# A change to a kernel

A Trainium2 kernel in raw Bass. Each change is traced through the code before it is run; then its result is given, and at the end why.

## The inputs

From the reference program:

~~~python
D_MODEL = 1024
BATCH = 1
SEQ = 2048
DEPTH = 1
GRID_W = 64
CTX_LEN = 256
N_HEADS = 8
N_KV_HEADS = 2
HEAD_DIM = 64
WINDOW = 128
BLOCK = 128
ROPE_BASE = 10000.0
M_HEADS = 4
M_DIM = 128
CHUNK = 128
CONV_W = 3
ATT_WIDTH = N_HEADS * HEAD_DIM
KV_WIDTH = N_KV_HEADS * HEAD_DIM
M_WIDTH = M_HEADS * M_DIM
MIX_WIDTH = ATT_WIDTH + M_WIDTH
IN_SPLITS = (ATT_WIDTH, KV_WIDTH, KV_WIDTH, M_WIDTH, M_WIDTH, M_WIDTH, M_WIDTH, 4 * M_HEADS)
IN_COLS = sum(IN_SPLITS)
N_EXPERTS = 16
EXPERT_FF = 512
CAPACITY = 2
EPS = 1e-6
NEG = -1e30
f32 = jnp.float32
D_MIX = D_MODEL
ATTN_HEADS = 4
QK_NOPE_DIM = 128
QK_ROPE_DIM = 64
QK_HEAD_DIM = QK_NOPE_DIM + QK_ROPE_DIM
V_HEAD_DIM = 128
ATTN_WIDTH = ATTN_HEADS * V_HEAD_DIM
Q_LORA_RANK = 256
KV_LORA_RANK = 128
ROPE_THETA = 10000.0
Q_BLOCK = 128
LRU_WIDTH = D_MIX - ATTN_WIDTH
LRU_HEADS = 4
LRU_BLOCK = LRU_WIDTH // LRU_HEADS
CONV_WIDTH = 4
LRU_C = 8.0
IN_PROJ_WIDTH = Q_LORA_RANK + KV_LORA_RANK + QK_ROPE_DIM + 2 * LRU_WIDTH
def setup_inputs(seed=0):
    out = dict(first_inputs(seed))
    for name, value in second_inputs(seed + 1).items():
        if name != "x":
            out[name + "_2"] = value
    return out
def setup_inputs(seed=0):
    import zlib
    import numpy as np
    out = dict(_drawn_inputs(seed))
    spreads = {}
    factors = {'norm1_w': 5.118,
     'norm2_w': 6.051,
     'q_norm_w': 8.0,
     'k_norm_w': 8.0,
     'sink': 8.0,
     'mlstm_norm_w': 5.51,
     'norm1_g_2': 3.895,
     'q_a_norm_2': 8.0,
     'kv_a_norm_2': 11.626,
     'q_norm_2': 8.0,
     'k_norm_2': 8.0,
     'lru_ba_2': 64.0,
     'lru_bx_2': 48.728,
     'attn_out_norm_2': 31.2,
     'lru_out_norm_2': 28.024,
     'b_router_group_2': 38.792,
     'b_router_expert_2': 45.272,
     'conv_b_2': 8.0,
     'norm2_g_2': 8.0}
    for name, (base, spread) in spreads.items():
        noise = np.random.default_rng([zlib.crc32(name.encode()), seed]).standard_normal(out[name].shape)
        drawn = base * np.exp(spread * noise) if base else spread * noise
        out[name] = __import__('jax').numpy.asarray(drawn.astype(out[name].dtype))
    for name, factor in factors.items():
        out[name] = (out[name] * factor).astype(out[name].dtype)
    return out
~~~

## The kernel

This version passes the check below. Parts that the changes do not touch are left out, as marked.

~~~python
from contextlib import ExitStack
import concourse.bass as bass
import numpy as np
from concourse import mybir
F32 = mybir.dt.float32
BF16 = mybir.dt.bfloat16
I32 = mybir.dt.int32
U32 = mybir.dt.uint32
ALU = mybir.AluOpType
ACT = mybir.ActivationFunctionType
AX = mybir.AxisListType.X
P = 128
D = 1024
KD = D // P
SEQ = 2048
CTX = 256
ROWS = CTX + SEQ
EPS = 1e-6
NEG = -1e30
BANK = 512
HEADS, KV_HEADS, HEAD = 8, 2, 64
# ... lines 22 to 24 left out
FM_COLS = 1024
TM1 = [(0, 512), (512, 256), (1792, 512), (2304, 272), (2576, 256)]
TM1_W = sum(n for _, n in TM1)
EXPERTS1, FF1, CAP = 16, 512, 256
# ... lines 29 to 35 stand in the diff
    def __init__(self, engine, sem, turn=0, per=0, first=0):
        self.engine, self.sem, self.base, self.n = engine, sem, turn * per + first, 0
    def done(self, ins):
        ins.then_inc(self.sem, 1)
        self.n += 1
        self.engine.wait_ge(self.sem, self.base + self.n)
# ... lines 42 to 51 left out
    def sb(self, name, shape, dt=F32):
        return self.stack.enter_context(self.nc.sbuf_tensor(f"{self.name}_{name}", shape, dt))
    def ps(self, name, shape, dt=F32):
        return self.stack.enter_context(self.nc.psum_tensor(f"{self.name}_{name}", shape, dt))
    def sem(self, name):
        self.sems.append(self.nc.alloc_semaphore(f"{self.name}_{name}"))
        return self.sems[-1]
    def block(self):
        return self.stack.enter_context(self.nc.Block())
def constants(nc, K):
# ... lines 62 to 66 left out
    filled, cut = nc.alloc_semaphore("const_filled"), nc.alloc_semaphore("const_cut")
    with nc.Block() as block:
        @block.gpsimd
        def _(pool):
# ... lines 71 to 74 left out
            pool.affine_select(out=K["ident"][:, :], in_=K["ident"][:, :], compare_op=ALU.not_equal, fill=1.0,
                               base=0, pattern=[[-1, P]], channel_multiplier=1).then_inc(cut, 1)
            pool.affine_select(out=K["tri_le"][:, :], in_=K["tri_le"][:, :], compare_op=ALU.is_ge, fill=0.0,
                               base=0, pattern=[[1, P]], channel_multiplier=-1).then_inc(cut, 1)
            pool.affine_select(out=K["tri_ge"][:, :], in_=K["tri_ge"][:, :], compare_op=ALU.is_ge, fill=0.0,
                               base=0, pattern=[[-1, P]], channel_multiplier=1).then_inc(cut, 1)
            pool.wait_ge(cut, 3)
class Modulation:
# ... lines 83 to 87 left out
    QUAD = P // ACROSS
# ... lines 89 to 92 left out
    def __init__(self, nc, s, results, K, vectors, w_mod, b_mod, norm1, norm2, rows_out, banks, turning_banks):
        NV = len(vectors)
        self.s, self.K, self.NV, self.vectors, self.rows_out = s, K, NV, vectors, rows_out
# ... lines 96 to 106 left out
        self.made, self.added, self.turned = s.sem("mod_made"), s.sem("mod_added"), s.sem("mod_turned")
        self.columns_ready, self.stored = s.sem("mod_columns_ready"), s.sem("mod_stored")
# ... lines 109 to 129 left out
    def product(self, pe, g, ks):
# ... lines 131 to 136 left out
        for k in ks:
            for j in range(self.ACROSS):
                mm = pe.matmul(self.banks[g % len(self.banks)][j * self.QUAD:(j + 1) * self.QUAD, :], self.c[:, k, :],
                               self.w[:, (g * self.ACROSS + j) % self.BUFS, k, :], start=(k == 0), stop=(k == KD - 1),
                               tile_position=(0, j * self.QUAD))
# ... lines 142 to 168 left out
    def put(self, sp):
        sp.wait_ge(self.added, self.TURNS)
        out = self.rows_out.rearrange("(a g j c) -> a j g c", a=1, j=self.ACROSS, c=BANK)
        for j in range(self.ACROSS):
            sp.dma_start(out[:, j, :, :], self.row[j * self.QUAD:j * self.QUAD + 1, :, :]).then_inc(self.stored, 16)
        sp.wait_ge(self.stored, 16 * self.ACROSS)
# ... lines 175 to 206 left out
def first_projection(nc, K, groups, w_in, rope, q_norm, k_norm, taps, tm_out, qT_out, kT_out, conv_out, tm_k, gate_rows):
# ... lines 208 to 212 left out
    U, NB = NF + NT, 3
    L = G + 2
    total = sum(g[1] for g in groups)
    with Stage(nc, "inp1") as s:
# ... lines 217 to 220 left out
        hT = s.sb("hT", [P, 2, KD, G])
# ... lines 222 to 235 left out
        psU = s.ps("psU", [P, NB, BANK])
# ... lines 237 to 246 left out
        (dch, rooted, x_scaled, turned, hT_ready, unit, fm_kept, tm_kept,
         w_ready, squared, summed, q_rooted, qch, rotated, q_turned, q_kept, q_stored,
         zeroed, edged, cch, conved, silued, scaled, y_stored, k_turned, k_kept, k_stored, gated, passed) = (s.sem(n) for n in names)
# ... lines 250 to 254 left out
        def late(g, by=1):
            return not isinstance(g, int) or g >= by
# ... lines 257 to 301 left out
        def _(dve):
# ... lines 303 to 370 left out
            def body(g, par, following):
# ... lines 372 to 377 left out
                for j in range(TB):
# ... lines 379 to 381 left out
                    for c, (lo, n) in enumerate(tm_chunks):
                        u = NF + j * NC + c
                        dve.wait_ge(unit, g * U + u + 1)
                        dve.tensor_copy(tm[:, j, at:at + n], psU[:, u % NB, 0:n]).then_inc(tm_kept, 1)
# ... lines 386 to 389 left out
                    dve.tensor_copy(gate_rows[:, bass.ds(g * TB + j, 1), :], tm[:, j, TM1_W - 16:TM1_W].unsqueeze(1)).then_inc(gated, 1)
# ... lines 391 to 403 left out
        def _(act):
# ... lines 405 to 408 left out
            def evacuate(g, par, i, xs, A, B):
                for j in range(TB):
                    for h in range(2):
# ... lines 412 to 416 left out
                        ins.then_inc(hT_ready, 1)
# ... lines 418 to 422 left out
            def q_keep(b):
                if late(b):
                    act.wait_ge(q_stored, b * 48)
                for j in range(TB):
                    act.wait_ge(q_turned, b * 3 + (j + 1))
                    act.activation(oT[:, j, :, :], psX[:, :].rearrange("p (g t) -> p g t", g=4), ACT.Copy).then_inc(q_kept, 1)
                act.wait_ge(q_turned, b * 3 + 3)
                act.activation(okT[:, :, :], psX[:, 0:TB * P].rearrange("p (j t) -> p j t", j=TB), ACT.Copy).then_inc(q_kept, 1)
            def gate_conv(b):
# ... lines 432 to 434 left out
                act.activation(y[:, 0:4, :], y[:, 0:4, :], ACT.Copy, scale=D2 ** -0.5).then_inc(scaled, 1)
            def k_keep(b, j):
# ... lines 437 to 439 left out
                act.activation(kt[:, j, :, :], psX[:, :].rearrange("p (h d) -> p h d", h=4), ACT.Copy).then_inc(k_kept, 1)
            def body(g, par, following):
# ... lines 442 to 445 left out
                for u in range(NF):
                    act.wait_ge(unit, g * U + u + 1)
                    act.activation(fm[:, par, u, 1:1 + G], psU[:, u % NB, 0:G], ACT.Copy).then_inc(fm_kept, 1)
# ... lines 449 to 470 left out
        def _(pe):
            def turn(g, par, i, xs, A, B):
                for j in range(TB):
                    pe.wait_ge(x_scaled, g * TB + j + 1)
                    for h in range(2):
                        if late(g):
                            pe.wait_ge(hT_ready, g * TB * 2 - TB * 2 + 2 * j + h + 1)
# ... lines 478 to 505 left out
            def body(g, par, following):
                pe.wait_ge(hT_ready, g * TB * 2 + TB * 2)
# ... lines 508 to 547 left out
        def _(pool):
            pool.memset(fm[:, :, :, :], 0.0).then_inc(zeroed, 1)
            def put_k(b):
                pool.wait_ge(k_kept, b * TB + TB)
                pool.sem_inc(passed, 1)
                pool.dma_start(kv[:, bass.ds(b * TB, TB), :], kt[:, :, :, :].rearrange("p j h d -> p j (h d)")).then_inc(k_stored, 16)
            def put_q(b):
                for j in range(TB):
                    pool.wait_ge(q_kept, b * 3 + (j + 1))
                    pool.sem_inc(passed, 1)
                    pool.dma_start(qv[:, :, bass.ds(b * G + j * P, P)], oT[:, j, :, :]).then_inc(q_stored, 16)
                pool.wait_ge(q_kept, b * 3 + 3)
                pool.sem_inc(passed, 1)
                pool.dma_start(kT_out[:, bass.ds(b * G, G)], okT[:, :, :].rearrange("p j t -> p (j t)")).then_inc(q_stored, 16)
            def put_y(b):
                pool.wait_ge(scaled, b + 1)
                pool.sem_inc(passed, 1)
# ... lines 565 to 588 left out
def window_attention(nc, K, tm1, qT, kT, sink, att_out):
    NBLK = SEQ // P
    SPAN = 3 * P
    KEYS = SPAN + CTX
    V0 = ATT_W + KV_W
    with Stage(nc, "att") as s:
# ... lines 595 to 615 left out
        shifted, sink_exped, done = s.sem("shifted"), s.sem("sink_exped"), s.sem("done")
        stored = [s.sem(f"stored{j}") for j in range(2)]
# ... lines 618 to 639 left out
        def _(sp):
# ... lines 641 to 643 left out
            def body(i, j, kind, first):
# ... lines 645 to 650 left out
                for kv in range(KV_HEADS):
                    rows = slice(kv * HEAD, (kv + 1) * HEAD)
# ... lines 653 to 657 left out
        def _(pool):
# ... lines 659 to 662 left out
            pool.affine_select(out=mv, in_=mv, compare_op=ALU.is_ge, fill=-NEG, base=0,
                               pattern=[[0, 3], [1, SPAN]], channel_multiplier=-1).then_inc(cut, 1)
            pool.wait_ge(cut, 1)
            pool.affine_select(out=mv, in_=mv, compare_op=ALU.is_ge, fill=-NEG, base=2 * P,
                               pattern=[[0, 3], [-1, SPAN]], channel_multiplier=1).then_inc(cut, 1)
# ... lines 668 to 782 left out
def gate_sums(nc, K, g, b_gates, out):
    NC = ROWS // P
    with Stage(nc, "gate") as s:
# ... lines 786 to 790 left out
        landed, dch, shrunk, exped, logged, summed, stored = (
# ... lines 792 to 835 left out
def mlstm(nc, K, fm, tm_k, tm1, gates, h_out):
# ... lines 837 to 840 left out
    with Stage(nc, "ml") as s:
# ... lines 842 to 849 left out
        G = s.sb("G", [P, 2, H, P])
# ... lines 851 to 867 left out
        stored = [s.sem(f"stored{x}") for x in range(2)]
# ... lines 869 to 893 left out
        def late(n, by):
            return not isinstance(n, int) or n >= by
# ... lines 896 to 1120 left out
def out_projection(nc, name, K, layer, att, h_dirs, mo_rows, lruT, norm_w, x_in, gate_row, w_out, scale2, shift2,
# ... lines 1122 to 1126 left out
    with Stage(nc, name) as s:
# ... lines 1128 to 1147 left out
        passed = s.sem("passed")
# ... lines 1149 to 1355 left out
def choose_rows(nc, K, logits, rows_out, gates_out, mod_results, mod_arrays):
    T, E = SEQ // P, EXPERTS1
    with Stage(nc, "choose") as s:
# ... lines 1359 to 1364 left out
        cnt = s.sb("cnt", [P, 3, E])
# ... lines 1366 to 1376 left out
        iota = s.sb("iota", [P, CAP], BF16)
# ... lines 1378 to 1543 left out
def experts(nc, name, K, units, J, FF, x_rows, table, wg, wu, wd, scale2, shift2, gates, gate_row, target, block_expert):
    FB = FF // P
    N = J * P
    scatter = block_expert is None
    WB = 2 if scatter else 4
    TURNS = units // WB
    with Stage(nc, name) as s:
# ... lines 1551 to 1554 left out
        xT = s.sb("xT", [P, 2, KD, N])
        sg = s.sb("sg", [P, 2, N])
        hT = s.sb("hT", [P, FB, N])
        y = s.sb("y", [P, 2, J, D])
        at = s.sb("at", [P, 2, J], I32)
        at_out = s.sb("at_out", [P, 2, J], I32)
# ... lines 1561 to 1564 left out
        psD = s.ps("psD", [P, 4, BANK])
# ... lines 1566 to 1568 left out
        stored = [s.sem(f"stored{j}") for j in range(2)]
# ... lines 1570 to 1575 left out
        def half(i, j):
# ... lines 1577 to 1616 left out
        def _(pool):
            def gather(i, j):
# ... lines 1619 to 1624 left out
                for r in range(J):
                    pool.indirect_dma_start(out=xg[:, p, r, :], out_offset=None, in_=x_rows,
                                            in_offset=bass.IndirectOffsetOnAxis(ap=at[:, p, r:r + 1], axis=0)
# ... lines 1628 to 1741 left out
ROPE, NOPE, VD = 64, 128, 128
# ... lines 1743 to 1746 left out
def second_projection(nc, K, x_in, scale1, shift1, w_in, positions, pos_row, inv, q_a_norm, kv_a_norm, w_q_b, w_kv_b, q_norm, k_norm,
                      conv_w, conv_b, w_a, b_a, w_x, b_x, lam, lru_norm, T_out, v_out, lru_out):
    TB, G, TURNS = 2, 256, SEQ // 256
# ... lines 1750 to 1756 left out
    SLOTS = ["L0", "L1", "G0", "G1", "Q00", "Q01", "K00", "K01", "G2", "G3", "Q10", "Q11", "K10", "K11",
             "T00", "T01", "T02", "T10", "T11", "T12", "N"]
    NS, XB = len(SLOTS), 4
# ... lines 1760 to 1767 left out
    with Stage(nc, "inp2") as s:
# ... lines 1769 to 1772 left out
        hT = s.sb("hT", [P, 2, KD, G])
# ... lines 1774 to 1813 left out
        psU = s.ps("psU", [P, 2, BANK])
# ... lines 1815 to 1833 left out
        def late(g, by=1):
            return not isinstance(g, int) or g >= by
# ... lines 1836 to 1881 left out
        def _(dve):
# ... lines 1883 to 1974 left out
            def heads(b, j):
# ... lines 1976 to 2010 left out
                dve.sem_inc(rotated, 1)
# ... lines 2012 to 2022 left out
            def scan(b):
# ... lines 2024 to 2038 left out
                dve.sem_inc(multiplied, 1)
# ... lines 2040 to 2046 left out
            def body(g, par, follows):
# ... lines 2048 to 2063 left out
                for j in range(TB):
                    dve.wait_ge(unit, g * U + NP + j + 1)
                    dve.tensor_copy(tm[:, j, :], psU[:, j, 0:TM2_W]).then_inc(tm_kept, 1)
# ... lines 2067 to 2081 left out
        def _(act):
# ... lines 2083 to 2086 left out
            def evacuate(g, par, q):
# ... lines 2088 to 2092 left out
                ins.then_inc(hT_ready, 1)
# ... lines 2094 to 2105 left out
            def take_latents(b, j):
# ... lines 2107 to 2109 left out
                act.activation(lT[:, j, 2, :], bank(f"L{j}")[:, 2 * P:3 * P], ACT.Copy, scale=kvn[:, 0:1]).then_inc(slot_kept, 1)
# ... lines 2111 to 2116 left out
            def take_heads(b, j):
# ... lines 2118 to 2121 left out
                for c in range(2):
                    taken(b, f"Q{j}{c}")
                    act.activation(qs[:, j, c, :], bank(f"Q{j}{c}")[:, 0:2 * QK], ACT.Copy).then_inc(slot_kept, 1)
                for c in range(2):
# ... lines 2126 to 2128 left out
                    act.activation(v[:, j, 2 * c:2 * c + 2, :], src[:, :, NOPE:2 * NOPE], ACT.Copy).then_inc(slot_kept, 1)
                act.wait_ge(slot_kept, b * NS + slot_at[f"K{j}1"] + 1)
                act.sem_inc(v_ready, 1)
# ... lines 2132 to 2152 left out
            def keep_turned(b, j):
# ... lines 2154 to 2160 left out
                act.sem_inc(kept, 1)
            def norm_root(b):
# ... lines 2163 to 2167 left out
                act.sem_inc(slot_kept, 1)
# ... lines 2169 to 2240 left out
        def _(pe):
            def turn(g, q):
# ... lines 2243 to 2245 left out
                if late(g) or q >= 2:
                    pe.wait_ge(hT_ready, g * (2 * TB) + q - 1)
# ... lines 2248 to 2312 left out
            def body(g, par, follows):
                pe.wait_ge(hT_ready, g * (2 * TB) + 2 * TB)
# ... lines 2315 to 2347 left out
        def _(pool):
            pool.memset(fm[:, :, :, :], 0.0).then_inc(zeroed, 1)
            pool.memset(carried[:, :, :], 0.0).then_inc(zeroed, 1)
            def put_lru(b):
                pool.wait_ge(final, b * LB + LB)
                pool.sem_inc(passed, 1)
                pool.dma_start(lru_out.rearrange("(k p) t -> p k t", p=P)[:, :, bass.ds(b * G, G)], lo[:, :, :]).then_inc(lru_stored, 16)
            def put_v(b, j):
                pool.wait_ge(v_ready, b * TB + (j + 1))
                pool.sem_inc(passed, 1)
                pool.dma_start(v_out[bass.ds(b * G + j * P, P), :], v[:, j, :, :].rearrange("p h d -> p (h d)")).then_inc(v_stored[j], 16)
            def put_turned(b, j):
                pool.wait_ge(kept, b * TB + (j + 1))
                pool.sem_inc(passed, 1)
# ... lines 2362 to 2381 left out
def latent_attention(nc, K, T_in, v_in, out):
# ... lines 2383 to 2388 left out
    NB = 5
    with Stage(nc, "lata") as s:
# ... lines 2391 to 2406 left out
        (masked, scored, hidden, bounded, exped, turned, kept_long, kept_short,
         mixed, rch, o_ready, through, o_free, passed) = (s.sem(n) for n in names)
        landed = [s.sem(f"landed{j}") for j in range(2)]
        stored = [s.sem(f"stored{j}") for j in range(2)]
# ... lines 2411 to 2422 left out
        before = [sum(groups[n % 2:n:2]) for n in range(NT)]
# ... lines 2424 to 2426 left out
        def _(sp):
            def body(i, j, h):
                sp.wait_ge(through, h + 1)
                sp.sem_inc(passed, 1)
# ... lines 2431 to 2435 left out
                for half in range(2):
                    rows = slice(ROPE * half, ROPE * half + ROPE)
# ... lines 2438 to 2443 left out
        def _(pe):
            pe.sem_inc(turned, ONE)
            pe.sem_inc(mixed, ONE)
            def body(i, j, h):
                def scores(n):
                    at, W = span(n)
                    t = tile_of[n]
                    for c0 in range(0, W, 2 * BANK):
# ... lines 2452 to 2455 left out
                        for half, c, m in banks:
                            rows = slice(ROPE * half, ROPE * half + ROPE)
# ... lines 2458 to 2503 left out
        def _(dve):
            dve.sem_inc(kept_short, ONE)
            dve.sem_inc(o_ready, ONE)
# ... lines 2507 to 2533 left out
        def _(act):
            act.sem_inc(exped, ONE)
            act.sem_inc(kept_long, ONE)
            def body(i, j, h):
# ... lines 2538 to 2547 left out
                for n in range(NT):
                    if n % 2 == 0:
                        for g in range(groups[n]):
                            keep(n, g, h, act.wait_ge, lambda to, src: act.activation(to, src, ACT.Copy))
# ... lines 2552 to 2555 left out
        def _(pool):
            pool.sem_inc(through, 2)
            pool.sem_inc(o_free, 2 * ONE)
            def body(i, j, h):
                for n in range(NT):
                    t = tile_of[n]
                    pool.wait_ge(o_ready, h * NT + n + 1 + ONE)
                    pool.dma_start(out[t * P:(t + 1) * P, bass.ds(h * VD, VD)], o[:, n % 2, :]).then_inc(stored[n % 2], 16)
                    for q in ([n - 1] if n else []) + ([n] if n == NT - 1 else []):
                        pool.wait_ge(stored[q % 2], h * (NT // 2 * 16) + (q // 2 + 1) * 16)
                        pool.sem_inc(o_free, 1)
                pool.wait_ge(mixed, h * GH + GH + ONE)
                pool.sem_inc(through, 1)
# ... lines 2569 to 2575 stand in the diff
        lg = s.sb("lg", [P, T, G + E])
        bias = s.sb("bias", [P, G + E])
        gp = s.sb("gp", [P, T, G])
        gs = s.sb("gs", [P, 6, T])
# ... lines 2580 to 2589 left out
        cnt = s.sb("cnt", [P, 4, E])
        ci = s.sb("ci", [P, E], I32)
        lots = s.sb("lots", [P, BLOCKS2])
        below = s.sb("below", [P, BLOCKS2, E])
        nb = s.sb("nb", [P, BLOCKS2])
        df = s.sb("df", [P, 2, T])
# ... lines 2596 to 2602 stand in the diff
        (landed, dch, made, exp_in, exped, marked, counted, cleared, scattered, loaded,
         placed) = (s.sem(n) for n in names)
        block = s.block()
        @block.sync
        def _(sp):
            sp.dma_start(lg[:, :, :], logits.rearrange("(t p) e -> p t e", p=P)).then_inc(landed, 16)
            sp.dma_start(bias[:, 0:G], b_group.to_broadcast([P, G])).then_inc(landed, 16)
            sp.dma_start(bias[:, G:G + E], b_expert.to_broadcast([P, E])).then_inc(landed, 16)
        @block.gpsimd
# ... lines 2612 to 2623 stand in the diff
                           ).then_inc(cleared, 16)
            pool.wait_ge(cleared, 16)
            pool.wait_ge(placed, 1)
            for k in range(2):
                for t in range(T):
                    pool.indirect_dma_start(out=table_dram,
                                            out_offset=bass.IndirectOffsetOnAxis(ap=place[:, k, 1, t:t + 1], axis=0),
                                            in_=rows[:, k, t, :], in_offset=None).then_inc(scattered, 16)
# ... lines 2632 to 2638 stand in the diff
            act.wait_ge(exp_in, 1)
            act.activation(gp[:, :, :], gp[:, :, :], ACT.Exp).then_inc(exped, 1)
            act.wait_ge(exp_in, 2)
            act.activation(e[:, :, :], e[:, :, :], ACT.Exp).then_inc(exped, 1)
# ... lines 2643 to 2650 left out
        def _(dve):
# ... lines 2652 to 2690 left out
            for k in range(2):
                ch.done(dve.tensor_tensor(rows[:, k, :, 1].bitcast(F32), gs[:, 3 + k, :], gs[:, 5, :], ALU.mult))
            dve.tensor_tensor(M[:, :, :], oh[:, 0, :, :], oh[:, 1, :, :], ALU.add).then_inc(marked, 1)
            dve.wait_ge(counted, 1)
            ch.done(dve.memset(run[:, 0:1, :], 0.0))
            for t in range(1, T):
                ch.done(dve.tensor_tensor(run[:, t, :], run[:, t - 1, :], psC[:, 1, (t - 1) * E:t * E], ALU.add))
# ... lines 2698 to 2705 stand in the diff
            ch.done(dve.tensor_tensor(rank[:, :, :], rank[:, :, :], across(cnt[:, 3, :], E), ALU.add))
            for k in range(2):
# ... lines 2708 to 2716 stand in the diff
            ch.done(dve.tensor_tensor(below[:, :, :], lots[:, :].unsqueeze(2).to_broadcast([P, BLOCKS2, E]),
                                      cnt[:, 2, :].unsqueeze(1).to_broadcast([P, BLOCKS2, E]), ALU.is_ge))
# ... lines 2719 to 2730 stand in the diff
        h = s.sb("h", [P, 2, FF])
# ... lines 2732 to 2738 stand in the diff
        psT = s.ps("psT", [P, 2, BANK])
        psD = s.ps("psD", [P, 2, BANK])
# ... lines 2741 to 2751 stand in the diff
        def units(engine, body):
            for u in range(XB):
                body(u, u)
            with engine.Fori(1, NU // XB - 1) as i:
                for j in range(XB):
                    body(i * XB + j, j)
            for u in range(NU - XB, NU):
                body(u, u % XB)
        @block.sync
        def _(sp):
            sp.dma_start(gr[:, :], gate_row.to_broadcast([P, D])).then_inc(fixed, 16)
            def load(e, j):
                sp.dma_start(wu[:, j, :, :].rearrange("p k n -> p (k n)"), w_up[bass.ds(e, 1), :, :].rearrange("e p n -> p (e n)")
                             ).then_inc(landed[j], 16)
                sp.dma_start(wd[:, j, :, :].rearrange("p k n -> p (k n)"), w_down[bass.ds(e, 1), :, :].rearrange("e p n -> p (e n)")
                             ).then_inc(landed[j], 16)
            def flag(turn, j):
                sp.wait_ge(landed[j], turn * 32 + 32)
                sp.sem_inc(ready, 1)
            for e in range(WB):
                load(e, e)
                if e:
                    flag(0, e - 1)
            with sp.Fori(1, EXPERTS2 // WB) as i:
                for j in range(WB):
                    e = i * WB + j
                    free = sp.value_load(done_by[0:1, bass.ds(e - WB, 1)], min_val=1, max_val=NU)
                    sp.wait_ge(lowered, free)
                    sp.sem_inc(passed, 1)
                    load(e, j)
                    flag(i if j else i - 1, (j - 1) % WB)
            flag(EXPERTS2 // WB - 1, WB - 1)
        @block.gpsimd
        def _(pool):
            def gather(u, j):
                if late(u, XB):
                    pool.wait_ge(turned, u * 2 - (2 * XB - 2))
                pool.tensor_copy(at[:, j, :], row_from[:, bass.ds(u, 1)]).then_inc(at_ready, 1)
                pool.wait_ge(at_ready, u + 1)
                pool.sem_inc(passed, 1)
                pool.indirect_dma_start(out=xg[:, j, :], out_offset=None, in_=x_rows,
# ... lines 2793 to 2808 stand in the diff
                if late(u, 1):
                    put(u - 1, (j - 1) % 2)
            for u in range(XB):
# ... lines 2812 to 2819 stand in the diff
                pe.wait_ge(gathered[j], u * 4 + (16 - 4 * j))
                for q in range(2):
                    if late(u, 1):
                        pe.wait_ge(xT_ready, u * 2 - 1 + q)
                    for k in range(4 * q, 4 * q + 4):
                        mm = pe.transpose(psT[:, q, (k % 4) * P:(k % 4 + 1) * P], xg[:, j, k * P:(k + 1) * P], K["ident"][:, :])
                    mm.then_inc(turned, 1)
            def lower(u, p, slot):
# ... lines 2828 to 2854 stand in the diff
                pe.wait_ge(mixed, u + 1)
                if late(u, 1):
                    pe.wait_ge(hT_ready, u)
                for f in range(FB):
                    mm = pe.transpose(psH[:, f * P:(f + 1) * P], h[:, p, f * P:(f + 1) * P], K["ident"][:, :])
                mm.then_inc(h_turned, 1)
            turn(0, 0)
            units(pe, body)
            lower(NU - 1, 1, slot_of(NU - 1))
        @block.scalar
        def _(act):
            def evacuate(u, p):
                for q in range(2):
# ... lines 2868 to 2870 left out
                    for k in range(4 * q, 4 * q + 4):
                        ins = act.activation(xT[:, p, k, :], psT[:, q, (k % 4) * P:(k % 4 + 1) * P],
                                             ACT.Identity, scale=scale2[k], bias=shift2[k])
                    ins.then_inc(xT_ready, 1)
            def body(u, j):
                p = j % 2
                if not isinstance(u, int) or u + 1 < NU:
                    evacuate(u + 1, 1 - p)
                act.wait_ge(made, u + 1)
                if late(u, 2):
                    act.wait_ge(mixed, u - 1)
                act.activation(sg[:, p, :], psU[:, p, 0:FF], ACT.Silu).then_inc(silued, 1)
                act.wait_ge(h_turned, u + 1)
# ... lines 2884 to 2889 stand in the diff
        def _(dve):
            dve.wait_ge(fixed, 16)
            def give(u, p):
                dve.tensor_copy(gc[:, p, :], row_table[:, bass.ds(u, 1), 1].bitcast(F32)).then_inc(gc_ready, 1)
# ... lines 2894 to 2912 stand in the diff
    K = {}
    def scratch(name, shape, dt=F32):
        return nc.dram_tensor(name, list(shape), dt).ap()
    def columns(tile, lo, v):
        return [tile[:, lo + k, v:v + 1] for k in range(KD)]
    constants(nc, K)
    mod1, mod2 = scratch("mod1_out", [6 * D]), scratch("mod2_out", [6 * D])
    cols1, s11, s12 = modulation(nc, "mod1", K, [A["c"], A["c_ctx"]], A["w_mod"], A["b_mod"], A["norm1_w"], A["norm2_w"], mod1)
    def mod_row(m, n):
        return m.rearrange("(a n) -> a n", a=1)[:, n * D:(n + 1) * D]
    tm1 = scratch("tm1", [ROWS, TM1_W])
    qT, kT = scratch("qT", [4 * P, ROWS]), scratch("kT", [P, ROWS])
# ... lines 2925 to 2941 left out
    choose_rows(nc, K, lg1, rows1, gates1, mod2_results,
                ([A["c_2"]], A["w_ada_2"], A["b_ada_2"], A["norm1_g_2"], A["norm2_g_2"], mod2))
    experts(nc, "moe1", K, EXPERTS1, CAP // P, FF1, xn1, rows1[:, :, :].rearrange("p e h -> p (e h)"),
            A["w_gate"], A["w_up"], A["w_down"], columns(s12, 0, 0), columns(cols1, 24, 0),
            gates1[:, :, :].rearrange("p e h -> p (e h)"), mod_row(mod1, 5), x1, None)
    lotsT, v2, lruT = scratch("lotsT", [12, P, SEQ]), scratch("v2", [SEQ, A_HEADS * VD]), scratch("lruT", [L_W, SEQ])
    second_projection(nc, K, x1, columns(s21, 0, 0), columns(cols2, 0, 0), A["w_in_2"], A["positions_2"], A["positions_row"], A["inv_2"],
                      A["q_a_norm_2"], A["kv_a_norm_2"], A["w_q_b_2"], A["w_kv_b_2"], A["q_norm_2"], A["k_norm_2"],
                      A["conv_w_2"], A["conv_b_2"], A["lru_wa_2"], A["lru_ba_2"], A["lru_wx_2"], A["lru_bx_2"],
                      A["lru_lambda_2"], A["lru_out_norm_2"], lotsT, v2, lruT)
    att2 = scratch("att2", [SEQ, A_HEADS * VD])
    latent_attention(nc, K, lotsT, v2, att2)
    xn3 = scratch("xn3", [SEQ, D])
# ... lines 2955 to 2968 stand in the diff
def rows_apart(w):
    e, rows, n = w.shape
    return np.ascontiguousarray(w.reshape(e, rows // P, P, n).transpose(0, 2, 1, 3)).reshape(e, P, rows // P * n)
# ... lines 2972 to 2974 left out
def axial_rope():
    grid, n_freq = 64, HEAD // 4
    freqs = np.float32(10000.0) ** (-np.arange(n_freq, dtype=np.float32) / np.float32(n_freq))
    t = np.arange(SEQ)
    ang = np.concatenate([(t // grid)[:, None].astype(np.float32) * freqs, (t % grid)[:, None].astype(np.float32) * freqs], 1)
    rot = np.concatenate([np.cos(ang), np.sin(ang)], 1)
    still = np.concatenate([np.ones((CTX, 2 * n_freq)), np.zeros((CTX, 2 * n_freq))], 1)
    return np.concatenate([still, rot]).astype(np.float32)
def kernel(**inputs):
# ... lines 2984 to 3009 left out
    feeds, A = {}, {}
    for n, a in arrays.items():
        a = np.ascontiguousarray(a)
        feeds[f"in_{n}"] = a
        A[n] = nc.dram_tensor(f"in_{n}", list(a.shape), mybir.dt.from_np(a.dtype), kind="ExternalInput").ap()
# ... lines 3015 to 3018 left out
~~~

## The check

Each version is built for the chip and then run in the instruction-level simulator with its race detector on. The run must end, and the outputs must be finite and agree with the reference within bounds. A version can fail by a data race, a semaphore race, a deadlock, NaN or inf, wrong values, a read of memory that it has not written, or a refusal by the build. The simulator fills memory that was never written with NaN and refuses most reads of bytes that still belong to an earlier tile.

## Change 1, to the kernel above

~~~diff
--- before.py
+++ after.py
@@ -29,7 +29,9 @@
 TM2 = [(0, 448)]
 TM2_W = 448
 EXPERTS2, FF2, GROUPS2 = 32, 256, 4
-BLOCKS2 = 2 * SEQ // P + EXPERTS2
+HALF = P // 2
+BLOCKS2 = 2 * SEQ // HALF + EXPERTS2
+PAIRS2 = BLOCKS2 // 2
 TRASH = P
 SLOTS2 = 4
 class Chain:
@@ -2569,7 +2571,7 @@
             heads(pool, body)
             for j in range(2):
                 pool.wait_ge(stored[j], 16 * H * NT // 2)
-def route_rows(nc, K, logits, b_group, b_expert, table_dram, row_table, row_from, block_expert, block_slot, done_by):
+def route_rows(nc, K, logits, b_group, b_expert, table_dram, row_table, half_rows, row_from, block_expert, block_slot, done_by):
     T, E, G = SEQ // P, EXPERTS2, GROUPS2
     EG = E // G
     with Stage(nc, "route") as s:
@@ -2596,7 +2598,7 @@
         dest = s.sb("dest", [P, 2, T], I32)
         place = s.sb("place", [P, 2, 2, T], I32)
         rows = s.sb("rows", [P, 2, T, 2], I32)
-        empty = s.sb("empty", [P, BLOCKS2, 2], I32)
+        empty = s.sb("empty", [P, PAIRS2, 2], I32)
         psC = s.ps("psC", [P, 2, BANK])
         names = ("landed", "dch", "made", "exp_in", "exped", "marked", "counted", "cleared", "scattered", "loaded",
                  "placed")
@@ -2612,12 +2614,12 @@
         def _(pool):
             pool.iota(desc[:, :], pattern=[[-1, E]], base=E, channel_multiplier=0,
                       allow_small_or_imprecise_dtypes=True).then_inc(made, 1)
-            pool.iota(lots[:, :], pattern=[[P, BLOCKS2]], base=0, channel_multiplier=0,
+            pool.iota(lots[:, :], pattern=[[HALF, BLOCKS2]], base=0, channel_multiplier=0,
                       allow_small_or_imprecise_dtypes=True).then_inc(made, 1)
             pool.iota(rows[:, :, :, 0], pattern=[[0, 2], [P, T]], base=0, channel_multiplier=1).then_inc(made, 1)
             pool.memset(one[:, :], 1.0).then_inc(made, 1)
             pool.tensor_copy(tri[:, :], K["tri_le"][:, :]).then_inc(made, 1)
-            pool.iota(empty[:, :, 0], pattern=[[0, BLOCKS2]], base=SEQ, channel_multiplier=1).then_inc(made, 1)
+            pool.iota(empty[:, :, 0], pattern=[[0, PAIRS2]], base=SEQ, channel_multiplier=1).then_inc(made, 1)
             pool.memset(empty[:, :, 1], 0).then_inc(made, 1)
             pool.wait_ge(made, 7)
             pool.dma_start(table_dram.rearrange("(p b) o -> p (b o)", p=P), empty[:, :, :].rearrange("p b o -> p (b o)")
@@ -2632,7 +2634,9 @@
             pool.wait_ge(scattered, 16 * 2 * T)
             pool.dma_start(row_table[:, :, :].rearrange("p b o -> p (b o)"),
                            table_dram.rearrange("(p b) o -> p (b o)", p=P)).then_inc(loaded, 16)
-            pool.wait_ge(loaded, 16)
+            pool.dma_start(half_rows[:, :, :, :].rearrange("r h b o -> r h (b o)"),
+                           table_dram.rearrange("(h r b) o -> r h (b o)", h=2, r=HALF)).then_inc(loaded, 16)
+            pool.wait_ge(loaded, 32)
             pool.tensor_scalar(row_from[:, :], row_table[:, :, 0], float(SEQ - 1), None, ALU.min)
         @block.scalar
         def _(act):
@@ -2698,8 +2702,8 @@
             ch.done(dve.tensor_tensor(cnt[:, 0, :], run[:, T - 1, :], psC[:, 1, (T - 1) * E:T * E], ALU.add))
             ch.done(dve.tensor_tensor(rank[:, :, :], psC[:, 0, :].rearrange("p (t e) -> p t e", e=E), run[:, :, :], ALU.add))
             ch.done(dve.tensor_tensor(rank[:, :, :], rank[:, :, :], M[:, :, :], ALU.subtract))
-            ch.done(dve.tensor_scalar(ci[:, :], cnt[:, 0, :], float(P - 1), float(P), ALU.add, ALU.max))
-            ch.done(dve.tensor_scalar(ci[:, :], ci[:, :], 7, 7, ALU.logical_shift_right, ALU.logical_shift_left))
+            ch.done(dve.tensor_scalar(ci[:, :], cnt[:, 0, :], float(HALF - 1), float(HALF), ALU.add, ALU.max))
+            ch.done(dve.tensor_scalar(ci[:, :], ci[:, :], 6, 6, ALU.logical_shift_right, ALU.logical_shift_left))
             ch.done(dve.tensor_copy(cnt[:, 1, :], ci[:, :]))
             ch.done(dve.tensor_tensor_scan(cnt[:, 2, :], K["ones"][:, 0:E], cnt[:, 1, :], 0.0, ALU.mult, ALU.add))
             ch.done(dve.tensor_tensor(cnt[:, 3, :], cnt[:, 2, :], cnt[:, 1, :], ALU.subtract))
@@ -2708,9 +2712,10 @@
                 ch.done(dve.tensor_tensor(tmp[:, :, :], rank[:, :, :], oh[:, k, :, :], ALU.mult))
                 ch.done(dve.tensor_reduce(df[:, k, :], tmp[:, :, :], AX, ALU.add))
                 ch.done(dve.tensor_copy(dest[:, k, :], df[:, k, :]))
-                ch.done(dve.tensor_scalar(place[:, k, 0, :], dest[:, k, :], P - 1, 6, ALU.bitwise_and, ALU.logical_shift_left))
+                ch.done(dve.tensor_scalar(place[:, k, 0, :], dest[:, k, :], P - 1, None, ALU.bitwise_and))
+                ch.done(dve.tensor_scalar(place[:, k, 0, :], place[:, k, 0, :], float(PAIRS2), None, ALU.mult))
                 ch.done(dve.tensor_scalar(place[:, k, 1, :], dest[:, k, :], 7, None, ALU.logical_shift_right))
-                ins = dve.tensor_tensor(place[:, k, 1, :], place[:, k, 1, :], place[:, k, 0, :], ALU.bitwise_or)
+                ins = dve.tensor_tensor(place[:, k, 1, :], place[:, k, 1, :], place[:, k, 0, :], ALU.add)
                 if k == 0:
                     ch.done(ins)
             ins.then_inc(placed, 1)
@@ -2719,12 +2724,15 @@
             ch.done(dve.tensor_reduce(nb[:, :], below[:, :, :], AX, ALU.add))
             ch.done(dve.tensor_scalar(block_expert[:, :], nb[:, :], float(E - 1), None, ALU.min))
             ch.done(dve.tensor_scalar(block_slot[:, :], block_expert[:, :], SLOTS2 - 1, None, ALU.bitwise_and))
-            ch.done(dve.tensor_scalar(done_by[:, :], cnt[:, 2, :], 1.0 / P, None, ALU.mult))
-def routed_experts(nc, K, x_rows, row_table, row_from, block_expert, block_slot, done_by, w_up, w_down, scale2, shift2, gate_row, out):
-    name, FF, FB, NU, WB, XB = "moe2", FF2, FF2 // P, BLOCKS2, SLOTS2, 4
+            ch.done(dve.tensor_scalar(done_by[:, :], cnt[:, 2, :], float(P - 1), None, ALU.add))
+            ch.done(dve.tensor_scalar(done_by[:, :], done_by[:, :], 7, None, ALU.logical_shift_right))
+def routed_experts(nc, K, x_rows, row_table, half_rows, row_from, block_expert, block_slot, done_by, w_up, w_down, scale2, shift2, gate_row, out):
+    name, FF, FB, NU, WB, XB = "moe2", FF2, FF2 // P, PAIRS2, SLOTS2, 4
     with Stage(nc, name) as s:
         wu = s.sb("wu", [P, WB, KD, 2 * FF])
         wd = s.sb("wd", [P, WB, FB, D])
+        bu = s.sb("bu", [P, 2, KD, 2 * FF])
+        bd = s.sb("bd", [P, 2, FB, D])
         xg = s.sb("xg", [P, XB, D])
         xT = s.sb("xT", [P, 2, KD, P])
         sg = s.sb("sg", [P, 2, FF])
@@ -2732,7 +2740,7 @@
         hT = s.sb("hT", [P, 2, FB, P])
         y = s.sb("y", [P, 2, D])
         at = s.sb("at", [P, XB, 1], I32)
-        at_out = s.sb("at_out", [P, 2, 1], I32)
+        at_out = s.sb("at_out", [HALF, 2, 2, 1], I32)
         gc = s.sb("gc", [P, 2, 1])
         gr = s.sb("gr", [P, D])
         psU = s.ps("psU", [P, 2, BANK])
@@ -2741,11 +2749,11 @@
         psH = s.ps("psH", [P, BANK])
         landed = [s.sem(f"landed{j}") for j in range(WB)]
         gathered = [s.sem(f"gathered{j}") for j in range(XB)]
-        stored = [s.sem(f"stored{j}") for j in range(2)]
+        stored = s.sem("stored")
         names = ("fixed", "ready", "at_ready", "at_out_ready", "gc_ready", "turned", "xT_ready", "made", "silued", "mixed",
-                 "h_turned", "hT_ready", "lowered", "y_ready", "passed")
+                 "h_turned", "hT_ready", "lowered", "y_ready", "passed", "up_copied", "down_copied")
         (fixed, ready, at_ready, at_out_ready, gc_ready, turned, xT_ready, made, silued, mixed,
-         h_turned, hT_ready, lowered, y_ready, passed) = (s.sem(n) for n in names)
+         h_turned, hT_ready, lowered, y_ready, passed, up_copied, down_copied) = (s.sem(n) for n in names)
         block = s.block()
         def late(u, by):
             return not isinstance(u, int) or u >= by
@@ -2793,16 +2801,19 @@
                                         in_offset=bass.IndirectOffsetOnAxis(ap=at[:, j, :], axis=0)
                                         ).then_inc(gathered[j], 16)
             def put(u, p):
-                pool.tensor_copy(at_out[:, p, :], row_table[:, bass.ds(u, 1), 0]).then_inc(at_out_ready, 1)
-                pool.wait_ge(at_out_ready, u + 1)
-                pool.sem_inc(passed, 1)
-                pool.wait_ge(y_ready, u * 2 + 2)
-                pool.sem_inc(passed, 1)
-                if late(u, 1):
-                    pool.wait_ge(stored[1 - p], u * 8 + 8 * p)
+                for half in range(2):
+                    rows = slice(half * HALF, half * HALF + HALF)
+                    pool.tensor_copy(at_out[:, p, half, :], half_rows[:, half, bass.ds(u, 1), 0]).then_inc(at_out_ready, 1)
+                    pool.wait_ge(at_out_ready, u * 2 + (half + 1))
                     pool.sem_inc(passed, 1)
-                pool.indirect_dma_start(out=out, out_offset=bass.IndirectOffsetOnAxis(ap=at_out[:, p, :], axis=0),
-                                        in_=y[:, p, :], in_offset=None, compute_op=ALU.add).then_inc(stored[p], 16)
+                    if half == 0:
+                        pool.wait_ge(y_ready, u * 2 + 2)
+                        pool.sem_inc(passed, 1)
+                    if late(u, 1) or half:
+                        pool.wait_ge(stored, u * 32 + 16 * half)
+                        pool.sem_inc(passed, 1)
+                    pool.indirect_dma_start(out=out, out_offset=bass.IndirectOffsetOnAxis(ap=at_out[:, p, half, :], axis=0),
+                                            in_=y[rows, p, :], in_offset=None, compute_op=ALU.add).then_inc(stored, 16)
             def body(u, j):
                 if late(u, 1) and (not isinstance(u, int) or u + XB - 1 < NU):
                     gather(u + (XB - 1), (j - 1) % XB)
@@ -2812,8 +2823,7 @@
                 gather(u, u)
             units(pool, body)
             put(NU - 1, 1)
-            for p in range(2):
-                pool.wait_ge(stored[p], 16 * NU // 2)
+            pool.wait_ge(stored, 32 * NU)
         @block.tensor
         def _(pe):
             def turn(u, j):
@@ -2828,27 +2838,34 @@
                 pe.wait_ge(hT_ready, u + 1)
                 if late(u, 1):
                     pe.wait_ge(y_ready, u * 2)
+                pe.wait_ge(down_copied, u + 1)
                 for n in range(2):
                     for f in range(FB):
-                        mm = pe.matmul(psD[:, n, :], hT[:, p, f, :],
-                                       wd[:, bass.ds(slot, 1), f, n * BANK:(n + 1) * BANK].rearrange("p a n -> p (a n)"),
-                                       start=(f == 0), stop=(f == FB - 1))
+                        c = slice(n * BANK, (n + 1) * BANK)
+                        pe.matmul(psD[0:HALF, n, :], hT[:, p, f, 0:HALF],
+                                  wd[:, bass.ds(slot, 1), f, c].rearrange("p a n -> p (a n)"),
+                                  start=(f == 0), stop=(f == FB - 1), tile_position=(0, 0))
+                        mm = pe.matmul(psD[HALF:P, n, :], hT[:, p, f, HALF:P], bd[:, p, f, c],
+                                       start=(f == 0), stop=(f == FB - 1), tile_position=(0, HALF))
                 mm.then_inc(lowered, 1)
             def slot_of(u):
-                return pe.value_load(block_slot[0:1, bass.ds(u, 1)], min_val=0, max_val=WB - 1)
+                return pe.value_load(block_slot[0:1, bass.ds(u * 2, 1)], min_val=0, max_val=WB - 1)
             def body(u, j):
                 p = j % 2
                 if not isinstance(u, int) or u + 1 < NU:
                     turn(u + 1, (j + 1) % XB)
-                e = pe.value_load(block_expert[0:1, bass.ds(u, 1)], min_val=0, max_val=EXPERTS2 - 1)
+                e = pe.value_load(block_expert[0:1, bass.ds(u * 2, 1)], min_val=0, max_val=EXPERTS2 - 1)
                 slot = slot_of(u)
                 pe.wait_ge(ready, e + 1)
+                pe.wait_ge(up_copied, u + 1)
                 pe.wait_ge(xT_ready, u * 2 + 2)
                 if late(u, 2):
                     pe.wait_ge(mixed, u - 1)
                 for k in range(KD):
-                    mm = pe.matmul(psU[:, p, :], xT[:, p, k, :], wu[:, bass.ds(slot, 1), k, :].rearrange("p a n -> p (a n)"),
-                                   start=(k == 0), stop=(k == KD - 1))
+                    pe.matmul(psU[0:HALF, p, :], xT[:, p, k, 0:HALF], wu[:, bass.ds(slot, 1), k, :].rearrange("p a n -> p (a n)"),
+                              start=(k == 0), stop=(k == KD - 1), tile_position=(0, 0))
+                    mm = pe.matmul(psU[HALF:P, p, :], xT[:, p, k, HALF:P], bu[:, p, k, :],
+                                   start=(k == 0), stop=(k == KD - 1), tile_position=(0, HALF))
                 mm.then_inc(made, 1)
                 if late(u, 1):
                     lower(u - 1, 1 - p, slot_of(u - 1))
@@ -2884,6 +2901,17 @@
                 if late(u, 2):
                     act.wait_ge(lowered, u - 1)
                 act.activation(hT[:, p, :, :], psH[:, 0:FF].rearrange("p (f t) -> p f t", f=FB), ACT.Copy).then_inc(hT_ready, 1)
+                if not isinstance(u, int) or u + 1 < NU:
+                    copy_down(u + 1, 1 - p)
+            def copy_down(u, p):
+                e = act.value_load(block_expert[0:1, bass.ds(u * 2 + 1, 1)], min_val=0, max_val=EXPERTS2 - 1)
+                slot = act.value_load(block_slot[0:1, bass.ds(u * 2 + 1, 1)], min_val=0, max_val=WB - 1)
+                act.wait_ge(ready, e + 1)
+                if late(u, 2):
+                    act.wait_ge(lowered, u - 1)
+                act.activation(bd[:, p, :, :].rearrange("p f n -> p (f n)").unsqueeze(1),
+                               wd[:, bass.ds(slot, 1), :, :].rearrange("p a f n -> p a (f n)"), ACT.Copy).then_inc(down_copied, 1)
+            copy_down(0, 0)
             evacuate(0, 0)
             units(act, body)
         @block.vector
@@ -2894,19 +2922,30 @@
                 dve.wait_ge(gc_ready, u + 1)
                 dve.wait_ge(lowered, u + 1)
                 if late(u, 2):
-                    dve.wait_ge(stored[p], u * 8 - 8 * p)
+                    dve.wait_ge(stored, u * 32 - 32)
                 for n in range(2):
                     c = slice(n * BANK, (n + 1) * BANK)
                     dve.scalar_tensor_tensor(out=y[:, p, c], in0=psD[:, n, :], scalar=gc[:, p, :], in1=gr[:, c],
                                              op0=ALU.mult, op1=ALU.mult).then_inc(y_ready, 1)
+            def copy_up(u, p):
+                e = dve.value_load(block_expert[0:1, bass.ds(u * 2 + 1, 1)], min_val=0, max_val=EXPERTS2 - 1)
+                slot = dve.value_load(block_slot[0:1, bass.ds(u * 2 + 1, 1)], min_val=0, max_val=WB - 1)
+                dve.wait_ge(ready, e + 1)
+                if late(u, 2):
+                    dve.wait_ge(made, u - 1)
+                dve.tensor_copy(bu[:, p, :, :].rearrange("p k n -> p (k n)").unsqueeze(1),
+                                wu[:, bass.ds(slot, 1), :, :].rearrange("p a k n -> p a (k n)")).then_inc(up_copied, 1)
             def body(u, j):
                 p = j % 2
+                if not isinstance(u, int) or u + 1 < NU:
+                    copy_up(u + 1, 1 - p)
                 dve.wait_ge(silued, u + 1)
                 if late(u, 2):
                     dve.wait_ge(h_turned, u - 1)
                 dve.tensor_tensor(h[:, p, :], sg[:, p, :], psU[:, p, FF:2 * FF], ALU.mult).then_inc(mixed, 1)
                 if late(u, 1):
                     give(u - 1, 1 - p)
+            copy_up(0, 0)
             units(dve, body)
             give(NU - 1, 1)
 def hybrid_blocks(nc, A, out):
@@ -2955,14 +2994,15 @@
     lg3 = scratch("lg3", [SEQ, GROUPS2 + EXPERTS2])
     out_projection(nc, "out2", K, 2, att2, None, None, lruT, A["attn_out_norm_2"], x1, mod_row(mod2, 2),
                    A["w_out_2"], columns(s22, 0, 0), columns(cols2, 24, 0), A["w_router_2"], GROUPS2 + EXPERTS2, out, xn3, lg3)
-    row_table = nc.alloc_sbuf_tensor("row_table", [P, BLOCKS2, 2], I32)
-    row_from = nc.alloc_sbuf_tensor("row_from", [P, BLOCKS2], I32)
+    row_table = nc.alloc_sbuf_tensor("row_table", [P, PAIRS2, 2], I32)
+    half_rows = nc.alloc_sbuf_tensor("half_rows", [HALF, 2, PAIRS2, 2], I32)
+    row_from = nc.alloc_sbuf_tensor("row_from", [P, PAIRS2], I32)
     block_expert = nc.alloc_sbuf_tensor("block_expert", [P, BLOCKS2], I32)
     block_slot = nc.alloc_sbuf_tensor("block_slot", [P, BLOCKS2], I32)
     done_by = nc.alloc_sbuf_tensor("done_by", [P, EXPERTS2], I32)
-    table_dram = scratch("table", [P * BLOCKS2, 2], I32)
-    route_rows(nc, K, lg3, A["b_router_group_2"], A["b_router_expert_2"], table_dram, row_table, row_from, block_expert, block_slot, done_by)
-    routed_experts(nc, K, xn3, row_table, row_from, block_expert, block_slot, done_by, A["w_up_2"], A["w_down_2"],
+    table_dram = scratch("table", [P * PAIRS2, 2], I32)
+    route_rows(nc, K, lg3, A["b_router_group_2"], A["b_router_expert_2"], table_dram, row_table, half_rows, row_from, block_expert, block_slot, done_by)
+    routed_experts(nc, K, xn3, row_table, half_rows, row_from, block_expert, block_slot, done_by, A["w_up_2"], A["w_down_2"],
                    columns(s22, 0, 0), columns(cols2, 24, 0), mod_row(mod2, 5), out)
 def column(v):
     return np.ascontiguousarray(np.asarray(v).reshape(-1, P).T)
~~~

### Trace

1. The diff, hunk by hunk.
- Constants: `HALF` = 64, `BLOCKS2` = 4096/64 + 32 = 96, `PAIRS2` = 48.
- `route_rows`: new argument `half_rows`; `empty` is [128, 48, 2]; `lots` steps by 64; a second load from `table_dram` on `loaded` (wait 32); counts are padded to 64; `place` = (dest & 127)·48 + (dest >> 7); `done_by` becomes a ceiling over 128.
- `routed_experts`: NU = 48; new `bu` [128,2,8,512], `bd` [128,2,2,1024]; `at_out` is [64,2,2,1]; a single `stored`; new `up_copied`, `down_copied`.
- Pool `put`: two scatter-adds per unit, 64 rows each. Final wait 32·NU.
- PE: each matmul is split into column tiles (0,0) and (0,64) of `psU`, `psD`; tables are read at `u * 2`.
- ACT `copy_down` fills `bd`; DVE `copy_up` fills `bu`, both one unit ahead, from block `u * 2 + 1`.
- `hybrid_blocks`: shapes, `half_rows` allocation.

2. Table layout. Does the padded total fit? Each expert's rows round up to 64, at least 64, so the total is at most 4096 + 32·64 = 6144 = 96·64 = 48·128. Then dest >> 7 ≤ 47 and the index is at most 127·48 + 47 = 6143, inside `table_dram` [6144, 2]. Products stay below 2^24, so the fp32 multiply is exact. `"(h r b) o"` gives index (h·64 + r)·48 + b, the same row as partition h·64 + r of `row_table`. Both loads follow `scattered` and `wait_ge(loaded, 32)` is the full count of both.

3. Space in moe2, KiB per partition: wu 64, wd 32, bu 32, bd 16, xg 16, xT 8, sg 2, h 2, hT 2, y 8, gr 4, total 186, plus small tables. The tensors allocated outside the stage are partly left out. The printed sum stands about 20 KiB under 208.

4. PSUM. The two column tiles write partitions 0–63 and 64–127 of one bank. The Trainium skill, "PSUM — Partial Sum Buffer", states that a first matmul clears bits only on the quadrants it writes and that different column tiles may share a bank, so the two `start=(k == 0)` groups do not disturb each other. The output start partitions 0 and 64 match `tile_position`. Only the last matmul increments `made` and `lowered`; the skill, "TensorE: Matmul & The Clock Gate", states that matmuls finish in program order.

5. `stored` arithmetic. Unit u, half h waits for 32u + 16h: u=0,h=1 waits 16; u=1,h=0 waits 32; u=47,h=1 waits 1520, ending at 1536 = 32·48. Each scatter is issued only after all earlier ones have landed, so one is in flight at a time. DVE `give(u)` waits 32u − 32, the end of put(u−2), which last read `y[:, p]`. `at_out[:, p, half]` is rewritten in put(u) after put(u−1) half 1 waited for 32(u−1) + 16, past both scatters of u−2. Indices inside a half belong to one expert or to distinct trash rows SEQ + p.

6. Reuse of `bu`, `bd`. `copy_up(u)` waits `made` ≥ u−1, so the matmuls of unit u−2 on the same parity are finished. `copy_down(u)` waits `lowered` ≥ u−1 likewise. PE reads wait `up_copied` ≥ u+1 and `down_copied` ≥ u+1. The slot overwrite: expert e−4's last copy belongs to a unit below `done_by`, and `lowered` ≥ `done_by` follows both copies through those PE waits. No unordered access here.

7. The weight ring. SP, for e ≥ 4: `wait_ge(lowered, free)` with free = `done_by[e - WB]`, then `load(e, j)`, then the flag of expert e−1. So `ready` ≥ E+1 comes only after load(E+1) is issued, which needs `lowered` ≥ `done_by[E−3]` (for 3 ≤ E ≤ 30). With expert x's last half-block at index b(x), `done_by[x]` = ceil((b+1)/2) = floor(b/2) + 1: the unit holding that block must be lowered.

8. Before the change PE's body(u) waited `ready` ≥ e+1 with `lowered` able to reach u−1, since lower(u−1) stands after the wait. Every expert filled at least one unit, so `done_by[e−3]` ≤ u−2. That closed the ring.

9. The same question for the new waits. `copy_up(u+1)` stands first in DVE's body(u) and waits `ready` ≥ E+1, with E the expert of block 2u+3. How far can `lowered` get while DVE stands there? PE body(u) makes unit u, then runs lower(u−1), which waits `hT_ready` ≥ u and `y_ready` ≥ 2(u−1), both produced before DVE's body(u). It yields `lowered` = u. lower(u) stands in PE body(u+1), behind `pe.wait_ge(up_copied, u + 2)`, which only the blocked copy supplies. The ceiling is u.

10. The need is floor(b(E−3)/2) + 1 ≤ u, so b(E−3) ≤ 2u − 1. Experts E−2 and E−1 lie between b(E−3) and block 2u+3. If m blocks lie strictly between, b(E−3) = 2u + 2 − m, so m ≥ 3 is required. m = 2 occurs when E−2 and E−1 have one block each (64 rows or fewer) and E starts at the odd block 2u+3. Example: u = 5, blocks 10, 11, 12, 13 hold experts E−3, E−2, E−1, E; `done_by[E−3]` = 6, `lowered` stops at 5. SP waits for PE, PE for DVE, DVE for SP.

11. ACT and PE. `copy_down(u+1)` comes after `hT_ready` reaches u+1, and lower(u) still needs PE body(u+1) to pass `up_copied`, which has already passed the same `ready` value on DVE. PE's own wait for block 2u needs b(e−3) ≤ 2u − 3 against b ≤ 2u − 3 at worst, which holds. Only the DVE wait can close a cycle.

12. Does the data give m = 2? The mean load is 128 rows, two blocks. But the inputs scale `b_router_group_2` by 38.8, `b_router_expert_2` by 45.3 and `norm2_g_2` by 8. Large biases push routing toward few groups and experts, and `ALU.max` with 64 gives every near-empty expert exactly one block. In a run of one-block experts the parity condition is met by every second expert: four in a row, or three with suitable parity, suffice. A starved group of 8 experts gives it on every schedule. The base scale of the biases and the routing lines are left out, so the actual counts cannot be formed.

13. Tail blocks take expert 31 through the `min`, and `ready` reaches 32 by the last flag, subject to the same ring. The new `value_load` calls on ACT and DVE read tables written in the previous stage; the stage boundary lines are left out.

14. Weighing. Races, space and layout close in steps 2 to 6. The ring in steps 9 and 10 is a true cycle whenever two adjacent experts have one block each and the next, up to expert 30, starts on an odd block, independent of timing. The scaled router biases make that routing likely. The forecast is a hang in moe2: DVE at `dve.wait_ge(ready, e + 1)` in `copy_up`, SP at `sp.wait_ge(lowered, free)`. Only a balanced routing would let the run through.

Verdict before the run: it deadlocks (chance of passing: 17 in 100).

### Result

The version deadlocked.

~~~text
DeadlockException: Deadlock detected!
simulate(): machine quiescent with 5 timeline(s) still parked — deadlock:
  Core 0: SP waits for PE, PE waits for DVE, DVE waits for SP.
  The program has branches, so an instruction said to be still to come may never run.
  Core 0: SP is stuck at I-19438 (EventSemaphore, just before kernel.py:2772): moe2_lowered (Sem123) is 9 and must be >= 10. PE I-20685 (Matmult, kernel.py:2848) adds 1 on each pass of its loop, and PE is stuck in that loop at I-20852; 8 more instructions would add to it.
  Core 0: PE is stuck at I-20852 (EventSemaphore, just before kernel.py:2876): moe2_mixed (Sem120) is 9 and must be >= 10. DVE I-22655 (TensorTensor, kernel.py:2945) adds 1 on each pass of its loop, and DVE is stuck in that loop at I-22707; 7 more instructions would add to it.
  Core 0: DVE is stuck at I-22707 (EventSemaphore, just before kernel.py:2936): moe2_ready (Sem112) is 12 and must be >= 13. SP I-19421 (EventSemaphore, just before kernel.py:2786) adds 1 on each pass of its loop, and SP is stuck in that loop at I-19438; 4 more instructions would add to it.
  Core 0: ACT is stuck at I-22123 (EventSemaphore, just before kernel.py:2903): moe2_h_turned (Sem121) is 9 and must be >= 10. PE I-20689 (Matmult, kernel.py:2876) adds 1 on each pass of its loop, and PE is stuck in that loop at I-20852; 7 more instructions would add to it.
  ... the rest is left out
~~~

## Trying a fix

Steps 7, 9 and 10 found this ring: SP holds `moe2_lowered` at 9 of 10, PE `moe2_mixed` at 9 of 10, DVE `moe2_ready` at 12 of 13. The repair must flag loaded expert 12 before SP waits for expert 13's slot.

~~~diff
--- before.py
+++ after.py
@@ -2784,9 +2784,9 @@
                 for j in range(WB):
                     e = i * WB + j
+                    flag(i if j else i - 1, (j - 1) % WB)
                     free = sp.value_load(done_by[0:1, bass.ds(e - WB, 1)], min_val=1, max_val=NU)
                     sp.wait_ge(lowered, free)
                     sp.sem_inc(passed, 1)
                     load(e, j)
-                    flag(i if j else i - 1, (j - 1) % WB)
             flag(EXPERTS2 // WB - 1, WB - 1)
         @block.gpsimd
~~~

The copy for block 2u+3 now needs only `done_by[E-4]`. Three experts fill at least three blocks between, so that expert ends by block 2u-1 and the need is u, exactly the ceiling of `lowered`. ACT has the same bound and PE's block 2u needs u-1. Flag counts and order are kept, and no space is added. The risk is a later fault in units or final values that the hang hid. Chance of passing: 88 in 100.

The patched version passed the check.

The run confirms that the ring of waits is open for this routing and that no race or wrong value stood behind it; the patched version was not run on a chip. The arithmetic in the forecast covers any routing, so the fault is cured. What is given up is an overlap: inside the loop SP issues no load until the previous expert's weights have landed.

## Why change 1 failed

The rule comes from the code: a wait placed a unit ahead must not need a value that a count can reach only after the same engine's later work. Before the change the late flag was safe because only PE waited on `ready`, for its current unit, and every expert filled a whole unit. The waits of the failing version are unsatisfiable on any schedule, so a chip would hang too with this routing (not run).

The trace in hindsight. Steps 9 and 10 decided it. PE is parked at `pe.wait_ge(mixed, u + 1)` in body(u), ahead of the wait that step 9 quotes, with the same ceiling u. Step 11's "Only the DVE wait can close a cycle" holds. Step 12 guessed the routing from the scale factors, with the counts left out; the result settles it: experts 10 and 11 took one block each. Step 14's "Only a balanced routing would let the run through" is too strong: an uneven routing gets past this wait too, unless two adjacent one-block experts are followed by one that starts on an odd block. Steps 3 and 13 rested on left-out lines; the build and the patched version's full run close those doubts.

To carry over. When a change makes an engine wait one unit ahead on a ring's ready count, or lets several ring items share a unit, compute how far the release count can climb while that engine is blocked and compare it with the loader's wait for the smallest items, including any lag in the ready flag.
